# A change to a kernel

A Trainium2 kernel in raw Bass. Each change is traced through the code before it is run; then its result is given, and at the end why.

## The inputs

From the reference program:

~~~python
D_MODEL = 1024
BATCH = 1
SEQ = 512
DEPTH = 1
DEC_BATCH = 8
DEC_SEQ = 1
PAST_LEN = 4096
PAGE_SIZE = 128
ATT_GROUPS = ((128, 1), (512, 4), (2048, 16))
HEADS_PER_GROUP = 4
HEAD_DIM = 64
N_ATT_GROUPS = len(ATT_GROUPS)
N_ATT_HEADS = N_ATT_GROUPS * HEADS_PER_GROUP
ATT_OUT = HEADS_PER_GROUP * HEAD_DIM
QKV_GROUP = 3 * ATT_OUT
Q_BLOCK = 128
SSM_WIDTH = D_MODEL // 2
SSM_GROUP_CH = 16
SSM_GROUPS = SSM_WIDTH // SSM_GROUP_CH
SSM_STATE = 64
DT_MIN = 1e-3
DT_MAX = 1e-1
MEM_TOKENS = 256
MEM_HEADS = 4
MEM_HEAD_DIM = D_MODEL // 8
MEM_WIDTH = MEM_HEADS * MEM_HEAD_DIM
N_BRANCHES = 3
SSM_COL = N_ATT_GROUPS * QKV_GROUP
MEMQ_COL = SSM_COL + SSM_WIDTH
GATE_COL = MEMQ_COL + MEM_WIDTH
IN_COLS = GATE_COL + N_BRANCHES * D_MODEL
MOE_GROUPS = 4
EXPERTS_PER_GROUP = 8
N_EXPERTS = MOE_GROUPS * EXPERTS_PER_GROUP
TOP_K = 2
D_EXPERT = D_MODEL // 2
MOE_BLOCK = 128
RMS_EPS = 1e-6
kernel_name = 'hybrid_dilated_s5_hmoe_decode_step'
~~~

The reference program's inputs, by name, type and shape:

~~~text
x_prompt: float32 [1, 512, 1024]
x_sample: float32 [8, 1, 1024]
cache_swa0_k: float32 [1, 8, 128, 4, 64]
cache_swa0_v: float32 [1, 8, 128, 4, 64]
cache_swa1_k: float32 [1, 8, 512, 4, 64]
cache_swa1_v: float32 [1, 8, 512, 4, 64]
cache_swa2_k: float32 [1, 8, 2048, 4, 64]
cache_swa2_v: float32 [1, 8, 2048, 4, 64]
cache_mem_k: float32 [1, 8, 256, 4, 128]
cache_mem_v: float32 [1, 8, 256, 4, 128]
state_ssm_re: float32 [1, 8, 32, 64]
state_ssm_im: float32 [1, 8, 32, 64]
mem_prompt: float32 [1, 256, 1024]
norm1: float32 [1, 1024]
w_in: float32 [1, 1024, 6400]
lam_re: float32 [1, 32, 64]
lam_im: float32 [1, 32, 64]
log_dt: float32 [1, 32]
ssm_b_re: float32 [1, 32, 64, 16]
ssm_b_im: float32 [1, 32, 64, 16]
ssm_c_re: float32 [1, 32, 16, 64]
ssm_c_im: float32 [1, 32, 16, 64]
ssm_d: float32 [1, 512]
w_glu: float32 [1, 512, 512]
b_glu: float32 [1, 512]
w_att_out: float32 [1, 256, 1024]
w_ssm_out: float32 [1, 512, 1024]
w_mem_out: float32 [1, 512, 1024]
w_o: float32 [1, 1024, 1024]
norm_mem: float32 [1, 1024]
w_mk: float32 [1, 1024, 512]
w_mv: float32 [1, 1024, 512]
norm2: float32 [1, 1024]
w_grp: float32 [1, 1024, 4]
b_grp: float32 [1, 4]
w_exp: float32 [1, 1024, 32]
b_exp: float32 [1, 32]
w1: float32 [1, 32, 1024, 512]
w3: float32 [1, 32, 1024, 512]
w2: float32 [1, 32, 512, 1024]
norm_f: float32 [1024]
~~~

## The kernel

This version passes the check below. Parts that the changes do not touch are left out, as marked.

~~~python
from contextlib import ExitStack
import concourse.bass as bass
import numpy as np
from concourse import mybir
F32 = mybir.dt.float32
U32 = mybir.dt.uint32
I32 = mybir.dt.int32
ALU = mybir.AluOpType
ACT = mybir.ActivationFunctionType
AX = mybir.AxisListType.X
P = 128
D = 1024
KT = D // P
SEQ, NB = 512, 8
TOK = SEQ + NB
HALF = TOK // 2
NCLS = 4
WINDOWS = (128, 512, 2048)
DILS = (1, 4, 16)
NG, NH, DH = 3, 4, 64
ATT = NH * DH
SSMW, SG, SCH, SST = 512, 32, 16, 64
NJ = SG * SST // P
CH = 8
NCH = SEQ // CH
YC = NCH + NB
XC = YC + NB
LEVELS = 6
MEM, MH, MD = 256, 4, 128
NE, NGRP, EPG, FE = 32, 4, 8, 512
FT = FE // P
CAP = 64
MAXP = -(-TOK // CAP)
NT = 5
ROWS = (P, P, P, P, NB)
EPS = 1e-6
BIG = 1e30
ATT_SCALE = DH ** -0.5
MEM_SCALE = MD ** -0.5
TWO_PI = 2 * np.pi
ROUND = 1.5 * 2.0 ** 23
PI_A = 6.28125
PI_B = float(np.float32(np.floor((TWO_PI - PI_A) * 2 ** 22) / 2 ** 22))
PI_C = float(np.float32(TWO_PI - PI_A - PI_B))
T_QKV, T_MQ = 4, 22
N_PROJ, N_MEMT, N_GATE = 26, 8, 24
N_FIRST = N_PROJ + N_MEMT
KB = 256
XN = 13
PROJ = 30
RING = 83
S5 = 91
MK = 187
TOTAL_KB = 207
WBUF = (S5 + 48, S5)
CONSTS = (("ident", P), ("triu", P), ("ones", P), ("smask", CH), ("esel", NB), ("rev4", NGRP),
          ("rev32", NE), ("yrow", NE), ("slot", CAP), ("tokid", NT), ("valid", NT),
          ("passes", MAXP), ("decbias", NG * P), ("eps", 1))
NCONST = sum(n for _, n in CONSTS)
def slope(h):
    return float(2.0 ** (-8.0 * (h + 1) / (NG * NH)))
def wait_from(eng, s, n):
    if n > 0:
        eng.wait_ge(s, n)
def build(nc, t):
    with ExitStack() as ctx:
        arena = ctx.enter_context(nc.sbuf_tensor("arena", [P, TOTAL_KB * KB], F32))
        bank = ctx.enter_context(nc.psum_tensor("bank", [P, 8, 512], F32))
        gather_rows = ctx.enter_context(nc.sbuf_tensor("gather_rows", [CAP, NE], U32))
        gather_cur = ctx.enter_context(nc.sbuf_tensor("gather_cur", [CAP, 2], U32))
        y_rows = ctx.enter_context(nc.sbuf_tensor("y_rows", [P, 2, NT], U32))
        n_pass = ctx.enter_context(nc.sbuf_tensor("n_pass", [1, 1], I32))
        def sem(name):
            return ctx.enter_context(nc.semaphore(name))
        def view(lo, dims):
            n = int(np.prod(dims))
            assert lo + n <= TOTAL_KB * KB, (lo, dims)
            v = arena[:, lo:lo + n]
            if len(dims) > 1:
                names = "abcd"[:len(dims)]
                v = v.rearrange(f"p ({' '.join(names)}) -> p {' '.join(names)}",
                                **dict(zip(names, dims)))
            return v
        def at(kb, *dims):
            return view(int(round(kb * KB)), dims)
        top = [0]
        def keep(*dims):
            v = view(top[0], dims)
            top[0] += int(np.prod(dims))
            assert top[0] <= XN * KB
            return v
# ... lines 92 to 96 left out
        ident, ones, eps_ap = c["ident"], c["ones"], c["eps"]
# ... lines 98 to 151 left out
        pr = at(work + 3, 6 * P)
        prT = at(MK, 6 * P)
        pm = [at(work, MEM), at(work + 1, MEM)]
        pmT = [at(MK + 4, MEM), at(MK + 5, MEM)]
        slot_k = [at(PROJ + 40, NG, 2, P), at(PROJ + 47, NG, 2, P)]
        slot_mk = [at(PROJ + 43, MH, MEM), at(PROJ + 50, MH, MEM)]
# ... lines 158 to 169 left out
        w_att, w_ssm, w_mem = at(PROJ, 2, D), at(PROJ + 8, 4, D), at(PROJ + 24, 4, D)
        w_o = [at(XN, 4, D), at(MK, 4, D)]
        x_rows = at(PROJ + 40, NT, D)
        h_rows = at(PROJ, NT, D)
        hn_rows = at(PROJ + 20, NT, D)
        gain2 = at(MK + 16, D)
        gain_f = at(XN + 12, D)
        hnT = [at(XN, KT, P), at(XN + 4, KT, P)]
        rtop = [0]
        def rt(*dims):
            v = view((PROJ + 40) * KB + rtop[0], dims)
            rtop[0] += int(np.prod(dims))
            assert rtop[0] <= 12 * KB
            return v
# ... lines 184 to 188 left out
        mtok = [rt(NT, NE), rt(NT, NE)]
        chosen, count, over = rt(NT, NE), rt(NE), rt(MAXP)
        slotk = [rt(NT), rt(NT)]
        gatek = [rt(NT), rt(NT)]
        row0 = [rt(NT), rt(NT)]
        inpass = [rt(NT), rt(NT)]
        gate_now = [rt(NT), rt(NT)]
        row_now = [rt(NT), rt(NT)]
        hot = [rt(NT, CAP), rt(NT, CAP)]
        wb = [(at(b, KT, FE), at(b + 16, KT, FE), at(b + 32, FT, D)) for b in WBUF]
        xg = [at(MK, D), at(MK + 4, D)]
        xgT = [at(MK + 8, KT, CAP), at(MK + 10, KT, CAP)]
        hT = [at(MK + 12, FT, CAP), at(MK + 13, FT, CAP)]
        sg = [at(MK + 14, FT, CAP), at(MK + 15, FT, CAP)]
        y_sb = [at(XN, D), at(XN + 4, D)]
        yk = [[at(PROJ + 20 + 8 * b + 4 * k, D) for k in range(2)] for b in range(2)]
        fin = [at(PROJ + 52 + 4 * b, D) for b in range(2)]
        names = ("cst", "ssmp", "x", "mem", "win0", "win1", "small", "wglu", "dist0", "kdec0", "kdec1",
                 "vdec0", "vdec1", "wout", "wo", "xr", "gain2", "gainf", "dt", "lrdt", "trig", "sq", "ss",
                 "rms", "xn", "mn", "tile", "evac", "vchain", "achain", "cplx", "job", "jobfree", "toep",
                 "ucomb", "sprev", "states", "yadd", "z", "ssm", "krows", "kout", "krest", "out", "S", "T", "nmax",
                 "exp", "pn", "PT", "ptc", "O", "oc", "gevac", "mS", "mnmax", "mexp", "mpn", "mPT", "mptc",
                 "mO", "moc", "dprod", "dkdone", "dcopy", "drow", "dnmax", "dexp", "dpd", "dback", "dbackc",
                 "dvdone", "doc", "Pj", "Pfree", "merged", "wo_mm", "h", "hss", "hrms", "hn", "hnout", "ht",
                 "hnT", "lg", "gmax", "gexp", "chosen", "rank", "rtab", "npass", "hot", "idxmm", "idx", "xg0",
                 "xg1", "cur", "xt", "xc", "gu", "sg", "hT", "y", "yc", "yo0", "yo1", "w13_0", "w13_1", "w2_0",
                 "w2_1", "yk0", "yk1", "fsum", "fadd", "yrow", "fss", "frms", "fin", "fout0", "fout1")
        s = {n: sem("s_" + n) for n in names + ("held",)}
        block = ctx.enter_context(nc.Block())
        class Jobs:
            def __init__(self):
                self.n = 0
            def take_pe(self, pe):
                wait_from(pe, s["jobfree"], self.n - 3)
                self.n += 1
                return bank[:, 4 + (self.n - 1) % 4, :]
            def take_act(self, act):
                act.wait_ge(s["job"], self.n + 1)
                self.n += 1
                return bank[:, 4 + (self.n - 1) % 4, :]
        J_ST = NJ * 2 // 4
        J_K = SG // 4
        J_UC = 4 * CH // 4
        J_U = -(-SG // 6)
        J_X = 2 * 3
        J_Y = SG // 4
        J_YT = 4 * 2
        J_GLU = 4 * 2
        E_ST = J_ST
        E_K = E_ST + J_K
        E_UC = E_K + J_UC
        E_U = E_UC + J_U
        E_X = E_U + J_X
        E_Y = E_X + J_Y
        E_YT = E_Y + J_YT
        E_GLU = E_YT + J_GLU
        J_KV = NG * 2 * NCLS
        E_KV = E_GLU + J_KV
        E_KVD = E_KV + NG
        E_MEM = E_KVD + 4
        KV = [(g, kv, r) for g in range(NG) for kv in (0, 1) for r in range(NCLS)]
        @block.sync
        def _(sp):
            sp.dma_start(ssm_in, t["ssm_in"]).then_inc(s["ssmp"], 16)
            sp.dma_start(xn, t["xT"]).then_inc(s["x"], 16)
            sp.dma_start(cst, t["consts"]).then_inc(s["cst"], 16)
            with sp.Fori(0, (N_FIRST + N_GATE) // 2) as i2:
                for u in range(2):
                    sp.wait_ge(s["tile"], i2 * 2 + (u + 1))
                    sp.dma_start(ring[u], t["w_stream"][bass.ds(i2 * 2 + u, 1)].rearrange(
                        "o p k c -> (o p) k c")).then_inc(s[f"win{u}"], 16)
            sp.wait_ge(s["moc"], 4 * MH)
            for b in range(2):
# ... lines 262 to 280 left out
            sp.dma_start(w_o[0], t["w_o"][:, 0:4, :]).then_inc(s["wo"], 16)
            sp.wait_ge(s["krest"], 16 * (2 * NG + 2))
            sp.dma_start(w_o[1], t["w_o"][:, 4:8, :]).then_inc(s["wo"], 16)
            sp.wait_ge(s["dvdone"], NB)
            for T in range(4):
                sp.dma_start(x_rows[:, T, :], t["x_prompt"].rearrange("(a r) c -> r a c", r=NCLS)[T]
                             ).then_inc(s["xr"], 16)
            sp.dma_start(x_rows[0:NB, 4, :], t["x_sample"]).then_inc(s["xr"], 16)
            sp.dma_start(gain2, t["norm2"].partition_broadcast(P)).then_inc(s["gain2"], 16)
            sp.wait_ge(s["wo_mm"], NT)
            sp.dma_start(gain_f, t["norm_f"].partition_broadcast(P)).then_inc(s["gainf"], 16)
            for T in range(NT):
                sp.wait_ge(s["hn"], T + 1)
                sp.dma_start(t["hn_dram"][T * P:T * P + ROWS[T], :], hn_rows[0:ROWS[T], T, :]
                             ).then_inc(s["hnout"], 16)
            sp.wait_ge(s["npass"], 1)
            n_p = sp.value_load(n_pass[0:1, 0:1], min_val=1, max_val=MAXP)
            with sp.Fori(0, n_p) as p:
                with sp.Fori(0, NE // 2) as e2:
                    for u in range(2):
                        w1, w3, w2 = wb[u]
                        e = e2 * 2 + u
                        for w, name in ((w1, "w1"), (w3, "w3")):
                            if name == "w1":
                                sp.wait_ge(s["gu"], p * NE + e2 * 2 + (u + 1))
                            sp.dma_start(w, t[name][bass.ds(e, 1)].rearrange(
                                "o (k p) f -> p (o k) f", p=P)).then_inc(s[f"w13_{u}"], 16)
                        sp.wait_ge(s["y"], p * NE + e2 * 2 + (u + 1))
                        sp.dma_start(w2, t["w2"][bass.ds(e, 1)].rearrange(
                            "o (f p) d -> p (o f) d", p=P)).then_inc(s[f"w2_{u}"], 16)
            for T in range(NT):
                sp.wait_ge(s["fin"], T + 1)
                if T < 4:
                    sp.dma_start(t["y_prompt"].rearrange("(a r) c -> r a c", r=NCLS)[T], fin[T % 2]
                                 ).then_inc(s[f"fout{T % 2}"], 16)
                else:
                    sp.dma_start(t["y_sample"], fin[T % 2][0:NB, :]).then_inc(s[f"fout{T % 2}"], 16)
            sp.wait_ge(s["fout0"], 3 * 16)
            sp.wait_ge(s["fout1"], 2 * 16)
        @block.gpsimd
        def _(pool):
# ... lines 322 to 328 left out
            pool.wait_ge(s["tile"], 2 + 2)
            with pool.Fori(0, NB) as b:
                for g in range(NG):
                    n = (WINDOWS[g] - 1) * ATT
                    for kv in "kv":
                        src = t[f"cache_swa{g}_{kv}"][bass.ds(b, 1)].rearrange("o m c -> o (m c)")
                        dst = t[f"sample_swa{g}_{kv}"][bass.ds(b, 1)].rearrange("o m c -> o (m c)")
                        pool.dma_start(dst[:, 0:n].rearrange("o (q x) -> (o q) x", q=16),
                                       src[:, ATT:ATT + n].rearrange("o (q x) -> (o q) x", q=16)
# ... lines 338 to 342 left out
            for k in range(CH):
                lo = (k % NCLS) * P + k // NCLS
                pool.tensor_copy(ucomb[:, :, k, 0:NCH], proj[:, 0:4, lo:lo + P - 1:2]).then_inc(s["ucomb"], 1)
            pool.tensor_copy(ucomb[:, :, 0, NCH:YC], proj[:, 0:4, SEQ:TOK]).then_inc(s["ucomb"], 1)
            pool.tensor_copy(ucomb[:, :, CH - 1, YC:XC], proj[:, 0:4, SEQ:TOK]).then_inc(s["ucomb"], 1)
# ... lines 348 to 372 left out
            pool.wait_ge(s["npass"], 1)
            n_p = pool.value_load(n_pass[0:1, 0:1], min_val=1, max_val=MAXP)
            with pool.Fori(0, n_p) as p:
                pool.wait_ge(s["idx"], p + 1)
                pool.sem_inc(s["held"], 1)
                with pool.Fori(0, NE // 2) as e2:
                    for u in range(2):
                        pool.wait_ge(s["xt"], p * NE + e2 * 2 + (u + 1))
                        pool.tensor_copy(gather_cur[:, u:u + 1], gather_rows[:, bass.ds(e2 * 2 + u, 1)]
                                         ).then_inc(s["cur"], 1)
                        pool.wait_ge(s["cur"], p * NE + e2 * 2 + (u + 1))
                        pool.sem_inc(s["held"], 1)
                        pool.indirect_dma_start(
                            out=xg[u][0:CAP, :], out_offset=None, in_=t["hn_dram"],
                            in_offset=bass.IndirectOffsetOnAxis(ap=gather_cur[:, u:u + 1], axis=0)
                        ).then_inc(s[f"xg{u}"], 16)
                for u in range(2):
                    pool.wait_ge(s[f"yo{u}"], p * (16 * NE // 2) + (16 * NE // 2 + 16))
                pool.wait_ge(s["yrow"], p * 2 + 2)
                for T in range(NT):
                    pool.wait_ge(s["fsum"], p * NT + (NT + T - 1 if T >= 2 else NT))
                    pool.sem_inc(s["held"], 1)
                    for k in range(2):
                        pool.indirect_dma_start(
                            out=yk[T % 2][k][0:ROWS[T], :], out_offset=None, in_=t["y_dram"],
                            in_offset=bass.IndirectOffsetOnAxis(ap=y_rows[0:ROWS[T], k, T:T + 1], axis=0)
                        ).then_inc(s[f"yk{T % 2}"], 16)
            pool.wait_ge(s["kout"], 16 * (2 * NG))
            pool.wait_ge(s["krest"], 16 * (2 * NG + 2))
            pool.wait_ge(s["out"], 16 * (2 + 2 * NG * NB))
        @block.tensor
        def _(pe):
            pe.sem_inc(s["tile"], 2)
            pe.sem_inc(s["gu"], 2)
            pe.sem_inc(s["y"], 2)
            pe.sem_inc(s["xt"], 2)
            pe.wait_ge(s["cst"], 16)
            for k in range(KT):
                pe.wait_ge(s["sq"], k + 1)
                for h in range(2):
                    last = pe.matmul(bank[:, h, 0:HALF], ones, sq[:, k, h * HALF:(h + 1) * HALF],
                                     start=k == 0, stop=k == KT - 1)
            last.then_inc(s["ss"], 1)
            for k in range(KT):
                pe.wait_ge(s["sq"], KT + k + 1)
                last = pe.matmul(bank[:, 6, 0:MEM], ones, sqm[:, k, :], start=k == 0, stop=k == KT - 1)
            last.then_inc(s["ss"], 1)
            pe.wait_ge(s["xn"], KT)
            with pe.Fori(0, N_PROJ // 2) as i2:
                for u in range(2):
                    pe.wait_ge(s[f"win{u}"], i2 * 16 + 16)
# ... lines 424 to 430 left out
            pe.wait_ge(s["mn"], KT)
            with pe.Fori(0, N_MEMT // 2) as i2:
                for u in range(2):
                    pe.wait_ge(s[f"win{u}"], i2 * 16 + 16 * (N_PROJ // 2 + 1))
# ... lines 435 to 441 left out
            for ri in range(2):
                for j4 in range(NJ // 4):
                    b = jobs.take_pe(pe)
                    for q in range(4):
                        last = pe.transpose(b[:, q * P:(q + 1) * P], ba[:, ri, j4 * 4 + q], ident)
                    last.then_inc(s["job"], 1)
            pe.wait_ge(s["cplx"], 2)
# ... lines 449 to 530 left out
            def gate_tile(i):
                wait_from(pe, s["gevac"], i)
                n = N_FIRST + i
                pe.wait_ge(s[f"win{n % 2}"], 16 * (n // 2 + 1))
                for k in range(KT):
                    for h in range(2):
                        last = pe.matmul(bank[:, h, 0:HALF], ring[n % 2][:, k, :],
                                         xn[:, k, h * HALF:(h + 1) * HALF], start=k == 0, stop=k == KT - 1)
                last.then_inc(s["tile"], 1)
            def scores(it):
                r, h = divmod(it, NH)
                o, q = 64 * (h % 2), h // 2
                wait_from(pe, s["T"], it)
                for g in range(NG):
                    keys = proj[o:o + 64, T_QKV + 6 * g + 2 + q, 0:SEQ] if g == 0 else \
                        proj[o:o + 64, T_QKV + 6 * g + 2 + q, r * P:(r + 1) * P]
                    out = bank[:, 2, :] if g == 0 else bank[:, 3, (g - 1) * P:g * P]
                    last = pe.matmul(out, proj[o:o + 64, T_QKV + 6 * g + q, r * P:(r + 1) * P], keys,
                                     start=True, stop=True)
                last.then_inc(s["S"], 1)
# ... lines 551 to 572 left out
            def mem_scores(it):
                r, h = divmod(it, MH)
                wait_from(pe, s["mexp"], it - 1)
                pe.matmul(bank[:, 2 + it % 2, 0:MEM], proj[:, T_MQ + h, r * P:(r + 1) * P], mkv[:, h, :],
                          start=True, stop=True).then_inc(s["mS"], 1)
# ... lines 578 to 673 left out
            pe.wait_ge(s["wo"], 32)
            pe.wait_ge(s["merged"], KT)
            for T in range(NT):
                if T == 4:
                    pe.wait_ge(s["h"], 1)
                b0 = (2 * T + 6) % 8
                for half in range(2):
                    for k in range(KT):
                        last = pe.matmul(bank[0:ROWS[T], b0 + half, :], gates[:, 3 * k, T * P:T * P + ROWS[T]],
                                         w_o[k // 4][:, k % 4, half * 512:(half + 1) * 512],
                                         start=k == 0, stop=k == KT - 1)
                last.then_inc(s["wo_mm"], 1)
            pe.wait_ge(s["h"], NT)
            for T in range(NT):
# ... lines 688 to 690 left out
                for k in range(KT):
                    last = pe.transpose(bank[:, 2 * (T % 2) + k // 4, k % 4 * P:k % 4 * P + n],
                                        hn_rows[0:n, T, k * P:(k + 1) * P], ident[0:n, 0:n])
                last.then_inc(s["ht"], 1)
                pe.wait_ge(s["hnT"], T + 1)
# ... lines 696 to 708 left out
            pe.wait_ge(s["npass"], 1)
            n_p = pe.value_load(n_pass[0:1, 0:1], min_val=1, max_val=MAXP)
            with pe.Fori(0, n_p) as p:
                pe.wait_ge(s["hot"], p + 1)
                for k in range(2):
                    for T in range(NT):
                        last = pe.matmul(bank[0:CAP, 7, 0:NE], hot[k][:, T, :], mtok[k][:, T, :],
                                         start=k == 0 and T == 0, stop=k == 1 and T == NT - 1)
                last.then_inc(s["idxmm"], 1)
                pe.wait_ge(s["idx"], p + 1)
                pe.sem_inc(s["held"], 1)
                with pe.Fori(0, NE // 2) as e2:
                    for u in range(2):
                        w1, w3, w2 = wb[u]
                        step = p * NE + e2 * 2
                        loads = p * (NE // 2) + e2
                        pe.wait_ge(s[f"xg{u}"], loads * 16 + 16)
                        pe.wait_ge(s["xc"], step + (u + 1))
                        pe.sem_inc(s["held"], 1)
                        for k in range(KT):
                            last = pe.transpose(bank[:, u, k * CAP:(k + 1) * CAP], xg[u][0:CAP, k * P:(k + 1) * P],
                                                ident[0:CAP, 0:CAP])
                        last.then_inc(s["xt"], 1)
                        pe.wait_ge(s["xc"], step + (u + 3))
                        pe.wait_ge(s["hT"], step + (u + 1))
                        pe.wait_ge(s[f"w13_{u}"], loads * 32 + 32)
                        for i, w in enumerate((w1, w3)):
                            for f in range(FT):
                                for k in range(KT):
                                    lo = (i * FT + f) * CAP
                                    last = pe.matmul(bank[:, 2 + u, lo:lo + CAP], w[:, k, f * P:(f + 1) * P],
                                                     xgT[u][:, k, :], start=k == 0, stop=k == KT - 1)
                        last.then_inc(s["gu"], 1)
                        pe.wait_ge(s["hT"], step + (u + 3))
                        pe.wait_ge(s["yc"], step + (u + 1))
                        pe.wait_ge(s[f"w2_{u}"], loads * 16 + 16)
                        for half in range(2):
                            for f in range(FT):
                                last = pe.matmul(bank[0:CAP, 4 + 2 * u + half, :], hT[u][:, f, :],
                                                 w2[:, f, half * 512:(half + 1) * 512],
                                                 start=f == 0, stop=f == FT - 1)
                        last.then_inc(s["y"], 1)
                pe.wait_ge(s["yc"], p * NE + (NE + 2))
        @block.scalar
        def _(act):
            act.sem_inc(s["evac"], 2)
            act.sem_inc(s["yc"], 2)
            for u in range(2):
                act.sem_inc(s[f"yo{u}"], 16)
            act.wait_ge(s["ssmp"], 16)
            act.activation(par[:, 0], ssm_in[:, 2], ACT.Exp).then_inc(s["dt"], 1)
# ... lines 760 to 770 left out
            act.activation(rmsm, bank[:, 6, 0:MEM], ACT.Sqrt, bias=eps_ap, scale=1.0 / D).then_inc(s["rms"], 1)
            with act.Fori(0, N_PROJ // 2) as i2:
                for u in range(2):
                    act.wait_ge(s["tile"], i2 * 2 + (u + 3))
                    dst = proj[:, bass.ds(i2 * 2 + u, 1), :].rearrange("p o (h t) -> p (o h) t", h=2)
                    act.activation(dst, bank[:, 2 * u:2 * u + 2, 0:HALF], ACT.Copy).then_inc(s["evac"], 1)
            with act.Fori(0, N_MEMT // 2) as i2:
                for u in range(2):
                    act.wait_ge(s["tile"], i2 * 2 + (N_PROJ + u + 3))
                    act.activation(mkv[:, bass.ds(i2 * 2 + u, 1), :].rearrange("p o t -> p (o t)"),
                                   bank[:, 2 * u, 0:MEM], ACT.Copy).then_inc(s["evac"], 1)
            jobs = Jobs()
            for ri in range(2):
                for j4 in range(NJ // 4):
                    b = jobs.take_act(act)
                    act.activation(state_in[:, ri, j4 * 4:j4 * 4 + 4, :].rearrange("p a b -> p (a b)"), b, ACT.Copy
                                   ).then_inc(s["jobfree"], 1)
            for j4 in range(NJ // 4):
                for odd in range(2):
                    b = jobs.take_act(act)
                    act.activation(kern[:, odd, j4 * 4:j4 * 4 + 4, :].rearrange("p a b -> p (a b)"), b, ACT.Copy
                                   ).then_inc(s["jobfree"], 1)
            for ct in range(4):
# ... lines 794 to 842 left out
            for g, kv, r in KV:
# ... lines 844 to 846 left out
                dst = k_rows[g % 2][:, r, :] if kv == 0 else v_rows[:, g, r, :]
                act.activation(dst, b[:, 0:ATT], ACT.Copy).then_inc(s["jobfree"], 1)
                if r == NCLS - 1:
                    act.wait_ge(s["jobfree"], jobs.n)
# ... lines 851 to 857 left out
            for kv in (1, 0):
                for m in range(2):
                    b = jobs.take_act(act)
                    act.activation((mv_rows if kv else mk_rows)[:, m, :], b, ACT.Copy).then_inc(s["jobfree"], 1)
                act.wait_ge(s["jobfree"], jobs.n)
                act.sem_inc(s["krows"], 1)
            def gate_out(i):
                act.wait_ge(s["tile"], 2 + N_FIRST + i + 1)
                act.activation(gates[:, i, :].rearrange("p (h t) -> p h t", h=2), bank[:, 0:2, 0:HALF], ACT.Exp,
                               scale=-1.0).then_inc(s["gevac"], 1)
            act.wait_ge(s["kout"], 16 * (2 * NG))
            for it in range(NCLS * NH):
# ... lines 870 to 876 left out
                act.activation(prT[:, 0:512], bank[:, 4, :], ACT.Copy)
                act.activation(prT[:, 512:768], bank[:, 5, 0:256], ACT.Copy).then_inc(s["ptc"], 1)
            for it in range(NCLS * MH):
                act.wait_ge(s["mnmax"], it + 1)
# ... lines 881 to 889 left out
                wait_from(act, s["mO"], it - 1)
                act.activation(pmT[it % 2], bank[:, 4 + it % 2, 0:MEM], ACT.Copy).then_inc(s["mptc"], 1)
            act.wait_ge(s["dnmax"], 2)
            act.activation(dsc[0:64].rearrange("p a b -> p (a b)"), dsc[0:64].rearrange("p a b -> p (a b)"),
# ... lines 894 to 897 left out
            act.wait_ge(s["dback"], 1)
            act.activation(dpT.rearrange("p a b -> p (a b)"), bank[:, 4, 0:NG * 64], ACT.Copy).then_inc(s["dbackc"], 1)
            act.activation(dmT.rearrange("p a b -> p (a b)"), bank[:, 5, 0:64], ACT.Copy).then_inc(s["dbackc"], 1)
            act.activation(dpn[0:NB].rearrange("p a b -> p (a b)"), bank[0:NB, 7, 0:NG * 64], ACT.Copy
                           ).then_inc(s["dbackc"], 1)
            for T in range(NT):
# ... lines 904 to 912 left out
            for T in range(NT):
# ... lines 914 to 918 left out
                act.activation(hnT[T % 2][:, 0:4, 0:n],
                               bank[:, 2 * (T % 2), :].rearrange("p (k a) -> p k a", k=4)[:, :, 0:n], ACT.Copy)
                act.activation(hnT[T % 2][:, 4:8, 0:n],
                               bank[:, 2 * (T % 2) + 1, :].rearrange("p (k a) -> p k a", k=4)[:, :, 0:n],
                               ACT.Copy).then_inc(s["hnT"], 1)
            act.wait_ge(s["gmax"], 1)
            act.activation(ex4.rearrange("p a b -> p (a b)"), ex4.rearrange("p a b -> p (a b)"), ACT.Exp
                           ).then_inc(s["gexp"], 1)
            act.wait_ge(s["gmax"], 2)
            act.activation(r5[5], r5[4], ACT.Exp).then_inc(s["gexp"], 1)
            act.wait_ge(s["npass"], 1)
            act.wait_ge(s["lg"], NT)
            n_p = act.value_load(n_pass[0:1, 0:1], min_val=1, max_val=MAXP)
            with act.Fori(0, n_p) as p:
                with act.Fori(0, NE // 2) as e2:
                    for u in range(2):
                        step = p * NE + e2 * 2
                        act.wait_ge(s["gu"], step + (u + 3))
                        act.wait_ge(s["hT"], step + (u + 1))
                        act.activation(sg[u].rearrange("p a b -> p (a b)"), bank[:, 2 + u, 0:FT * CAP], ACT.Silu
                                       ).then_inc(s["sg"], 1)
                        act.wait_ge(s["y"], step + (u + 3))
                        act.wait_ge(s[f"yo{u}"], (p * (NE // 2) + e2) * 16 + 16)
                        for half in range(2):
                            last = act.activation(y_sb[u][0:CAP, half * 512:(half + 1) * 512],
                                                  bank[0:CAP, 4 + 2 * u + half, :], ACT.Copy)
                        last.then_inc(s["yc"], 1)
                        act.wait_ge(s["yc"], step + (u + 3))
                        act.wait_ge(s["fsum"], p * NT + NT)
                        act.dma_start(t["y_slots"][bass.ds(e2 * 2 + u, 1)].rearrange("a c d -> (a c) d"),
                                      y_sb[u][0:CAP, :]).then_inc(s[f"yo{u}"], 16)
            for T in range(NT):
                n = ROWS[T]
                act.wait_ge(s["fsum"], n_p * NT + (T + 1))
                if T >= 2:
                    act.wait_ge(s[f"fout{T % 2}"], 16 * (T // 2))
                act.activation(fin[T % 2][0:n, :], h_rows[0:n, T, :], ACT.Square,
                               accum_out=stat[0:n, 42 + T:43 + T]).then_inc(s["fss"], 1)
                act.wait_ge(s["fss"], T + 1)
                act.activation(stat[0:n, 47 + T:48 + T], stat[0:n, 42 + T:43 + T], ACT.Sqrt, bias=eps_ap[0:n],
                               scale=1.0 / D).then_inc(s["frms"], 1)
        @block.vector
        def _(dve):
            TT, TS, STT = dve.tensor_tensor, dve.tensor_scalar, dve.scalar_tensor_tensor
            chain = [0]
            def then(*ins):
                for i in ins:
                    i.then_inc(s["vchain"], 1)
                chain[0] += len(ins)
                dve.wait_ge(s["vchain"], chain[0])
            dve.sem_inc(s["xc"], 2)
            dve.sem_inc(s["hT"], 2)
            dve.sem_inc(s["fsum"], NT)
            lr, li, dt = ssm_in[:, 0], ssm_in[:, 1], par[:, 0]
            lrdt, mag, ang, red, s1, sh = (par[:, i] for i in range(1, 7))
            dve.wait_ge(s["ssmp"], 16)
            dve.wait_ge(s["dt"], 1)
            TT(lrdt, lr, dt, ALU.mult).then_inc(s["lrdt"], 1)
            then(TT(ang, li, dt, ALU.mult))
            kk = par[:, 7]
            then(TS(kk, ang, 1.0 / TWO_PI, ROUND, ALU.mult, ALU.add))
# ... lines 980 to 1029 left out
            def ri(x, *idx):
                return [x[(slice(None), i) + idx] for i in range(2)]
            def wide(x, axis, shape):
                return x.unsqueeze(axis).to_broadcast([P] + list(shape))
# ... lines 1034 to 1097 left out
            def o_copy(it):
                r, h = divmod(it, NH)
                o = 64 * (h % 2)
                dve.wait_ge(s["O"], it + 1)
                dve.tensor_copy(attT[o:o + 64, h // 2, r * P:(r + 1) * P], bank[o:o + 64, 6, 0:P]
                                ).then_inc(s["oc"], 1)
# ... lines 1104 to 1124 left out
            def mo_copy(it):
                r, h = divmod(it, MH)
                dve.wait_ge(s["mO"], it + 1)
                dve.tensor_copy(memT[:, h, r * P:(r + 1) * P], bank[:, 6 + it % 2, 0:P]).then_inc(s["moc"], 1)
# ... lines 1129 to 1146 left out
            for half in range(2):
                dve.tensor_copy(ds_k[:, :, half * 32:half * 32 + 16],
                                bank[:, 1 + half, 0:NG * 64].rearrange("p (g r) -> p g r", g=NG)
                                [:, :, half * 32:half * 32 + 16]).then_inc(s["dcopy"], 1)
            dve.tensor_copy(ds_m.rearrange("p a b -> p (a b)"), bank[:, 3, 0:64]).then_inc(s["dcopy"], 1)
            dve.wait_ge(s["drow"], 1)
# ... lines 1153 to 1168 left out
            for g in range(NG):
                TS(dpd[0:64, g, :], ident[0:64, 0:64], dsc[0:64, g, P:P + 1], None, ALU.mult).then_inc(s["dpd"], 1)
            dve.wait_ge(s["dvdone"], NB)
            dve.tensor_copy(attT[:, :, SEQ:TOK], bank[:, 6, 0:16].rearrange("p (q b) -> p q b", q=2)
# ... lines 1173 to 1175 left out
            for j in range(KT):
# ... lines 1177 to 1184 left out
                then(TT(gates[:, 3 * j, :], gates[:, 3 * j, :], gates[:, 3 * j + 1, :], ALU.add))
                TT(gates[:, 3 * j, :], gates[:, 3 * j, :], gates[:, 3 * j + 2, :], ALU.add).then_inc(s["merged"], 1)
            dve.wait_ge(s["xr"], 16 * NT)
            for T in range(NT):
# ... lines 1189 to 1209 left out
            def over5(x, n):
                return x.unsqueeze(1).to_broadcast([P, NT, n])
            def first_max(out, x, mx, key, rev, n, kbest):
                then(dve.tensor_reduce(mx, x, AX, ALU.max))
                then(TT(key, x, wide(mx, 2, (NT, n)), ALU.is_equal))
                then(TT(key, key, over5(rev, n), ALU.mult))
                then(dve.tensor_reduce(kbest, key, AX, ALU.max))
                then(TT(out, over5(rev, n), wide(kbest, 2, (NT, n)), ALU.is_equal))
# ... lines 1218 to 1251 left out
            dve.wait_ge(s["npass"], 1)
            n_p = dve.value_load(n_pass[0:1, 0:1], min_val=1, max_val=MAXP)
            with dve.Fori(0, n_p) as p:
                for k in range(2):
                    TT(hot[k], over5(c["slot"], CAP), wide(slotk[k], 2, (NT, CAP)), ALU.is_equal
                       ).then_inc(s["rtab"], 1)
                dve.wait_ge(s["rtab"], p * 12 + 2)
                dve.sem_inc(s["hot"], 1)
                for k in range(2):
                    dve.tensor_reduce(inpass[k], hot[k], AX, ALU.add).then_inc(s["rtab"], 1)
                    TT(row_now[k], row0[k], slotk[k], ALU.add).then_inc(s["rtab"], 1)
                dve.wait_ge(s["rtab"], p * 12 + 6)
                for k in range(2):
                    TT(row_now[k], row_now[k], inpass[k], ALU.mult).then_inc(s["rtab"], 1)
                    TT(gate_now[k], gatek[k], inpass[k], ALU.mult).then_inc(s["rtab"], 1)
                    TS(slotk[k], slotk[k], -float(CAP), None, ALU.add).then_inc(s["rtab"], 1)
                dve.wait_ge(s["rtab"], p * 12 + 12)
                for k in range(2):
                    dve.tensor_copy(y_rows[:, k, :], row_now[k]).then_inc(s["yrow"], 1)
                dve.wait_ge(s["idxmm"], p + 1)
                dve.tensor_copy(gather_rows[:, :], bank[0:CAP, 7, 0:NE]).then_inc(s["idx"], 1)
                with dve.Fori(0, NE // 2) as e2:
                    for u in range(2):
                        step = p * NE + e2 * 2
                        dve.wait_ge(s["xt"], step + (u + 3))
                        dve.wait_ge(s["gu"], step + (u + 1))
                        dve.tensor_copy(xgT[u].rearrange("p a b -> p (a b)"), bank[:, u, :]).then_inc(s["xc"], 1)
                        dve.wait_ge(s["sg"], step + (u + 1))
                        dve.wait_ge(s["y"], step + (u + 1))
                        TT(hT[u].rearrange("p a b -> p (a b)"), sg[u].rearrange("p a b -> p (a b)"),
                           bank[:, 2 + u, FT * CAP:2 * FT * CAP], ALU.mult).then_inc(s["hT"], 1)
                for T in range(NT):
                    n = ROWS[T]
                    per = 96 if T % 2 == 0 else 64
                    dve.wait_ge(s[f"yk{T % 2}"], p * per + 32 * (T // 2 + 1))
                    STT(out=h_rows[0:n, T, :], in0=yk[T % 2][0][0:n, :], scalar=gate_now[0][0:n, T:T + 1],
                        in1=h_rows[0:n, T, :], op0=ALU.mult, op1=ALU.add).then_inc(s["fadd"], 1)
                    dve.wait_ge(s["fadd"], p * NT + (T + 1))
                    STT(out=h_rows[0:n, T, :], in0=yk[T % 2][1][0:n, :], scalar=gate_now[1][0:n, T:T + 1],
                        in1=h_rows[0:n, T, :], op0=ALU.mult, op1=ALU.add).then_inc(s["fsum"], 1)
# ... lines 1292 to 1298 left out
def shape_constants():
    c = {}
    i = np.arange(P)
    c["ident"] = np.eye(P)
    c["triu"] = (i[:, None] < i[None, :])
    c["ones"] = np.ones((P, P))
# ... lines 1305 to 1310 left out
    c["rev4"] = np.tile(NGRP - np.arange(NGRP), (P, 1))
    c["rev32"] = np.tile(NE - np.arange(NE), (P, 1))
    c["yrow"] = np.tile(np.arange(NE) * CAP, (P, 1))
    c["slot"] = np.tile(np.arange(CAP), (P, 1))
    c["tokid"] = i[:, None] + P * np.arange(NT)[None, :]
    c["valid"] = c["tokid"] < TOK
    c["passes"] = np.tile(CAP * np.arange(MAXP), (P, 1))
# ... lines 1318 to 1337 left out
def kernel(**inputs):
# ... lines 1339 to 1342 left out
    def feat(w):
        return w.reshape(-1, P, w.shape[-1]).transpose(1, 0, 2)
    def states(x):
        lead = x.shape[:-2]
        y = x.reshape(lead + (NJ, P))
        return np.moveaxis(y, -1, 0)
# ... lines 1349 to 1391 left out
    for name, x in a.items():
        x = np.ascontiguousarray(x)
        arrays["in_" + name] = x
        t[name] = nc.dram_tensor("in_" + name, x.shape, F32, kind="ExternalInput").ap()
    for name, shape in outs.items():
        t[name] = nc.dram_tensor("out_" + name, shape, F32, kind="ExternalOutput").ap()
    t["hn_dram"] = nc.dram_tensor("hn_dram", (TOK, D), F32).ap()
    t["y_dram"] = nc.dram_tensor("y_dram", (NE * CAP, D), F32).ap()
# ... lines 1400 to 1403 left out
    def swa(kind, g, kv):
        x = o[f"{kind}_swa{g}_{kv}"]
        return x.reshape(1, 1 if kind == "prompt" else NB, -1, NH, DH)
    def st_p(i):
        return np.ascontiguousarray(o["st_prompt"][:, i].T).reshape(1, 1, SG, SST)
    def st_d(i):
        return np.ascontiguousarray(o["st_dec"][:, i].transpose(2, 1, 0)).reshape(1, NB, SG, SST)
# ... lines 1411 to 1417 left out
~~~

## The check

Each version is built for the chip and then run in the instruction-level simulator with its race detector on. The run must end, and the outputs must be finite and agree with the reference within bounds. A version can fail by a data race, a semaphore race, a deadlock, NaN or inf, wrong values, a read of memory that it has not written, or a refusal by the build. The simulator fills memory that was never written with NaN and refuses most reads of bytes that still belong to an earlier tile.

## Change 1, to the kernel above

~~~diff
--- before.py
+++ after.py
@@ -195,12 +195,13 @@
         gate_now = [rt(NT), rt(NT)]
         row_now = [rt(NT), rt(NT)]
         hot = [rt(NT, CAP), rt(NT, CAP)]
-        wb = [(at(b, KT, FE), at(b + 16, KT, FE), at(b + 32, FT, D)) for b in WBUF]
+        wb = [(at(b, 2, KT, FE), at(b + 32, 2, 2, D)) for b in WBUF]
         xg = [at(MK, D), at(MK + 4, D)]
         xgT = [at(MK + 8, KT, CAP), at(MK + 10, KT, CAP)]
-        hT = [at(MK + 12, FT, CAP), at(MK + 13, FT, CAP)]
-        sg = [at(MK + 14, FT, CAP), at(MK + 15, FT, CAP)]
-        y_sb = [at(XN, D), at(XN + 4, D)]
+        hT = [at(MK + 12, 2, P), at(MK + 13, 2, P)]
+        sg = [at(MK + 14, FE // 2), at(MK + 15, FE // 2)]
+        hidden = [at(MK + 16, FE // 2), at(MK + 17, FE // 2)]
+        y_sb = [at(XN, D // 2), at(XN + 2, D // 2)]
         yk = [[at(PROJ + 20 + 8 * b + 4 * k, D) for k in range(2)] for b in range(2)]
         fin = [at(PROJ + 52 + 4 * b, D) for b in range(2)]
         names = ("cst", "ssmp", "x", "mem", "win0", "win1", "small", "wglu", "dist0", "kdec0", "kdec1",
@@ -211,7 +212,7 @@
                  "mO", "moc", "dprod", "dkdone", "dcopy", "drow", "dnmax", "dexp", "dpd", "dback", "dbackc",
                  "dvdone", "doc", "Pj", "Pfree", "merged", "wo_mm", "h", "hss", "hrms", "hn", "hnout", "ht",
                  "hnT", "lg", "gmax", "gexp", "chosen", "rank", "rtab", "npass", "hot", "idxmm", "idx", "xg0",
-                 "xg1", "cur", "xt", "xc", "gu", "sg", "hT", "y", "yc", "yo0", "yo1", "w13_0", "w13_1", "w2_0",
+                 "xg1", "cur", "xt", "xc", "gu", "sg", "hid", "ht2", "hT", "y", "yc", "yo0", "yo1", "w13_0", "w13_1", "w2_0",
                  "w2_1", "yk0", "yk1", "fsum", "fadd", "yrow", "fss", "frms", "fin", "fout0", "fout1")
         s = {n: sem("s_" + n) for n in names + ("held",)}
         block = ctx.enter_context(nc.Block())
@@ -249,6 +250,15 @@
         KV = [(g, kv, r) for g in range(NG) for kv in (0, 1) for r in range(NCLS)]
         @block.sync
         def _(sp):
+            def load_expert(u, e, n):
+                w13, w2 = wb[u]
+                sp.wait_ge(s["gu"], n * 2 + 2)
+                for i, name in enumerate(("w1", "w3")):
+                    sp.dma_start(w13[:, i], t[name][bass.ds(e, 1)].rearrange(
+                        "o (p k) f -> p (o k) f", p=P)).then_inc(s[f"w13_{u}"], 16)
+                sp.wait_ge(s["y"], n * 2 + 2)
+                sp.dma_start(w2, t["w2"][bass.ds(e, 1)].rearrange(
+                    "o (q p j) d -> p (o q) j d", q=2, p=P)).then_inc(s[f"w2_{u}"], 16)
             sp.dma_start(ssm_in, t["ssm_in"]).then_inc(s["ssmp"], 16)
             sp.dma_start(xn, t["xT"]).then_inc(s["x"], 16)
             sp.dma_start(cst, t["consts"]).then_inc(s["cst"], 16)
@@ -287,27 +297,24 @@
                              ).then_inc(s["xr"], 16)
             sp.dma_start(x_rows[0:NB, 4, :], t["x_sample"]).then_inc(s["xr"], 16)
             sp.dma_start(gain2, t["norm2"].partition_broadcast(P)).then_inc(s["gain2"], 16)
+            sp.wait_ge(s["merged"], KT)
+            load_expert(0, 0, 0)
             sp.wait_ge(s["wo_mm"], NT)
+            load_expert(1, 1, 1)
             sp.dma_start(gain_f, t["norm_f"].partition_broadcast(P)).then_inc(s["gainf"], 16)
             for T in range(NT):
                 sp.wait_ge(s["hn"], T + 1)
                 sp.dma_start(t["hn_dram"][T * P:T * P + ROWS[T], :], hn_rows[0:ROWS[T], T, :]
                              ).then_inc(s["hnout"], 16)
+            with sp.Fori(0, NE // 2 - 1) as e2:
+                for u in range(2):
+                    load_expert(u, e2 * 2 + (u + 2), e2 * 2 + (u + 2))
             sp.wait_ge(s["npass"], 1)
             n_p = sp.value_load(n_pass[0:1, 0:1], min_val=1, max_val=MAXP)
-            with sp.Fori(0, n_p) as p:
+            with sp.Fori(1, n_p) as p:
                 with sp.Fori(0, NE // 2) as e2:
                     for u in range(2):
-                        w1, w3, w2 = wb[u]
-                        e = e2 * 2 + u
-                        for w, name in ((w1, "w1"), (w3, "w3")):
-                            if name == "w1":
-                                sp.wait_ge(s["gu"], p * NE + e2 * 2 + (u + 1))
-                            sp.dma_start(w, t[name][bass.ds(e, 1)].rearrange(
-                                "o (k p) f -> p (o k) f", p=P)).then_inc(s[f"w13_{u}"], 16)
-                        sp.wait_ge(s["y"], p * NE + e2 * 2 + (u + 1))
-                        sp.dma_start(w2, t["w2"][bass.ds(e, 1)].rearrange(
-                            "o (f p) d -> p (o f) d", p=P)).then_inc(s[f"w2_{u}"], 16)
+                        load_expert(u, e2 * 2 + u, p * NE + e2 * 2 + u)
             for T in range(NT):
                 sp.wait_ge(s["fin"], T + 1)
                 if T < 4:
@@ -403,9 +410,10 @@
         @block.tensor
         def _(pe):
             pe.sem_inc(s["tile"], 2)
-            pe.sem_inc(s["gu"], 2)
-            pe.sem_inc(s["y"], 2)
+            pe.sem_inc(s["gu"], 4)
+            pe.sem_inc(s["y"], 4)
             pe.sem_inc(s["xt"], 2)
+            pe.sem_inc(s["ht2"], 2)
             pe.wait_ge(s["cst"], 16)
             for k in range(KT):
                 pe.wait_ge(s["sq"], k + 1)
@@ -719,35 +727,42 @@
                 pe.sem_inc(s["held"], 1)
                 with pe.Fori(0, NE // 2) as e2:
                     for u in range(2):
-                        w1, w3, w2 = wb[u]
+                        w13, w2 = wb[u]
                         step = p * NE + e2 * 2
                         loads = p * (NE // 2) + e2
                         pe.wait_ge(s[f"xg{u}"], loads * 16 + 16)
                         pe.wait_ge(s["xc"], step + (u + 1))
                         pe.sem_inc(s["held"], 1)
                         for k in range(KT):
-                            last = pe.transpose(bank[:, u, k * CAP:(k + 1) * CAP], xg[u][0:CAP, k * P:(k + 1) * P],
+                            last = pe.transpose(bank[:, u, k * CAP:(k + 1) * CAP], xg[u][0:CAP, k:D:KT],
                                                 ident[0:CAP, 0:CAP])
                         last.then_inc(s["xt"], 1)
                         pe.wait_ge(s["xc"], step + (u + 3))
+                        pe.wait_ge(s["hid"], step + (u + 1))
+                        pe.wait_ge(s[f"w13_{u}"], loads * 32 + 32)
+                        for k in range(KT):
+                            for q in range(2):
+                                last = pe.matmul(bank[64 * q:64 * q + CAP, 2 + u, :].rearrange("p (i f) -> p i f", i=2),
+                                                 xgT[u][:, k, :], w13[:, :, k, q * FE // 2:(q + 1) * FE // 2],
+                                                 start=k == 0, stop=k == KT - 1)
+                                if k == KT - 1:
+                                    last.then_inc(s["gu"], 1)
                         pe.wait_ge(s["hT"], step + (u + 1))
-                        pe.wait_ge(s[f"w13_{u}"], loads * 32 + 32)
-                        for i, w in enumerate((w1, w3)):
-                            for f in range(FT):
-                                for k in range(KT):
-                                    lo = (i * FT + f) * CAP
-                                    last = pe.matmul(bank[:, 2 + u, lo:lo + CAP], w[:, k, f * P:(f + 1) * P],
-                                                     xgT[u][:, k, :], start=k == 0, stop=k == KT - 1)
-                        last.then_inc(s["gu"], 1)
+                        pe.wait_ge(s["hid"], step + (u + 3))
+                        for j in range(2):
+                            last = pe.transpose(bank[:, 4 + u, j * P:(j + 1) * P], hidden[u][:, j:FE // 2:2], ident)
+                        last.then_inc(s["ht2"], 1)
                         pe.wait_ge(s["hT"], step + (u + 3))
                         pe.wait_ge(s["yc"], step + (u + 1))
                         pe.wait_ge(s[f"w2_{u}"], loads * 16 + 16)
-                        for half in range(2):
-                            for f in range(FT):
-                                last = pe.matmul(bank[0:CAP, 4 + 2 * u + half, :], hT[u][:, f, :],
-                                                 w2[:, f, half * 512:(half + 1) * 512],
+                        for f in range(FT):
+                            for q in range(2):
+                                last = pe.matmul(bank[64 * q:64 * q + CAP, 6 + u, :],
+                                                 hT[u][:, f % 2, f // 2 * CAP:(f // 2 + 1) * CAP],
+                                                 w2[:, f // 2, f % 2, q * 512:(q + 1) * 512],
                                                  start=f == 0, stop=f == FT - 1)
-                        last.then_inc(s["y"], 1)
+                                if f == FT - 1:
+                                    last.then_inc(s["y"], 1)
                 pe.wait_ge(s["yc"], p * NE + (NE + 2))
         @block.scalar
         def _(act):
@@ -933,20 +948,16 @@
                 with act.Fori(0, NE // 2) as e2:
                     for u in range(2):
                         step = p * NE + e2 * 2
-                        act.wait_ge(s["gu"], step + (u + 3))
-                        act.wait_ge(s["hT"], step + (u + 1))
-                        act.activation(sg[u].rearrange("p a b -> p (a b)"), bank[:, 2 + u, 0:FT * CAP], ACT.Silu
-                                       ).then_inc(s["sg"], 1)
-                        act.wait_ge(s["y"], step + (u + 3))
+                        act.wait_ge(s["gu"], p * (2 * NE) + e2 * 4 + (2 * u + 6))
+                        act.wait_ge(s["hid"], step + (u + 1))
+                        act.activation(sg[u], bank[:, 2 + u, 0:FE // 2], ACT.Silu).then_inc(s["sg"], 1)
+                        act.wait_ge(s["y"], p * (2 * NE) + e2 * 4 + (2 * u + 6))
                         act.wait_ge(s[f"yo{u}"], (p * (NE // 2) + e2) * 16 + 16)
-                        for half in range(2):
-                            last = act.activation(y_sb[u][0:CAP, half * 512:(half + 1) * 512],
-                                                  bank[0:CAP, 4 + 2 * u + half, :], ACT.Copy)
-                        last.then_inc(s["yc"], 1)
+                        act.activation(y_sb[u], bank[:, 6 + u, :], ACT.Copy).then_inc(s["yc"], 1)
                         act.wait_ge(s["yc"], step + (u + 3))
                         act.wait_ge(s["fsum"], p * NT + NT)
-                        act.dma_start(t["y_slots"][bass.ds(e2 * 2 + u, 1)].rearrange("a c d -> (a c) d"),
-                                      y_sb[u][0:CAP, :]).then_inc(s[f"yo{u}"], 16)
+                        act.dma_start(t["y_slots"][bass.ds(e2 * 2 + u, 1)].rearrange(
+                            "a c (q d) -> (a q) c d", q=2), y_sb[u]).then_inc(s[f"yo{u}"], 16)
             for T in range(NT):
                 n = ROWS[T]
                 act.wait_ge(s["fsum"], n_p * NT + (T + 1))
@@ -967,6 +978,7 @@
                 chain[0] += len(ins)
                 dve.wait_ge(s["vchain"], chain[0])
             dve.sem_inc(s["xc"], 2)
+            dve.sem_inc(s["hid"], 2)
             dve.sem_inc(s["hT"], 2)
             dve.sem_inc(s["fsum"], NT)
             lr, li, dt = ssm_in[:, 0], ssm_in[:, 1], par[:, 0]
@@ -1274,12 +1286,15 @@
                     for u in range(2):
                         step = p * NE + e2 * 2
                         dve.wait_ge(s["xt"], step + (u + 3))
-                        dve.wait_ge(s["gu"], step + (u + 1))
+                        dve.wait_ge(s["gu"], p * (2 * NE) + e2 * 4 + (2 * u + 2))
                         dve.tensor_copy(xgT[u].rearrange("p a b -> p (a b)"), bank[:, u, :]).then_inc(s["xc"], 1)
                         dve.wait_ge(s["sg"], step + (u + 1))
-                        dve.wait_ge(s["y"], step + (u + 1))
-                        TT(hT[u].rearrange("p a b -> p (a b)"), sg[u].rearrange("p a b -> p (a b)"),
-                           bank[:, 2 + u, FT * CAP:2 * FT * CAP], ALU.mult).then_inc(s["hT"], 1)
+                        dve.wait_ge(s["ht2"], step + (u + 1))
+                        TT(hidden[u], sg[u], bank[:, 2 + u, FE // 2:FE], ALU.mult).then_inc(s["hid"], 1)
+                        dve.wait_ge(s["ht2"], step + (u + 3))
+                        dve.wait_ge(s["y"], p * (2 * NE) + e2 * 4 + (2 * u + 2))
+                        dve.tensor_copy(hT[u].rearrange("p a b -> p (a b)"), bank[:, 4 + u, 0:2 * P]
+                                        ).then_inc(s["hT"], 1)
                 for T in range(NT):
                     n = ROWS[T]
                     per = 96 if T % 2 == 0 else 64
~~~

### Trace

1. Hunks in order.
- Views: `wb[u]` becomes `w13` (2,KT,FE) and `w2` (2,2,D). `hT`, `sg` and `y_sb` are reshaped, and `hidden` is new at MK+16 and MK+17. Semaphores `hid` and `ht2` are new.
- SP: `load_expert`; expert 0 loads after `merged`, expert 1 after `wo_mm`, 2..31 in a 15-trip loop ahead of `npass`, later passes in `Fori(1, n_p)`.
- PE: `gu` and `y` are seeded with 4, `ht2` with 2. The xg transpose is strided. Gate/up goes to bank 2+u in two partition halves, the hidden transpose to bank 4+u, y to bank 6+u.
- ACT: new counts, one `y_sb` copy, new store pattern.
- DVE: seeds `hid`; multiply into `hidden`; copy into `hT`.

2. Sizes. `w13` is 2*8*512 = 8192 floats, 32 KiB. `w2` is 4096 floats, 16 KiB at b+32. The buffers are 139..187 and 91..139. `hT` is 256 floats, and `sg` and `hidden` are 256 each, 1 KiB apart. `hidden` covers 203..205, inside the 207 limit. `y_sb` is 512 floats each at 13..15 and 15..17. None overlaps another in the expert phase: `xg` 187..195, `xgT` 195..199, `hT` 199..201, `sg` 201..203.

3. Does `hidden` land on something live? `gain2` is 203..207 and serves the hn stage. The first `hidden` write comes after DVE's `npass` and `sg` waits, and routing needs hn, so the gain's use is over. `y_sb` overlays `hnT` and `w_o[0]`; ACT waits `s["lg"], NT` before its loop.

4. Does the early load of expert 0 overwrite live data? It fills 139..187 after `merged` >= 8. Where `gates` lies is left out. If it starts at S5, tile i starts 2080*i bytes after 91 KiB, and tile 23 ends at 49920 bytes, 768 bytes into 139. The output projection reads only tiles 3k, up to 21, ending at 45760 bytes, below 139. Tiles 22 and 23 are read by the merge whose last add increments `merged`. That fits. Expert 1 fills 91..139 only after `s["wo_mm"], NT`. Other occupants of the region are in unseen lines, so this stays a residual doubt.

5. Can SP block itself? `merged` depends on branch weights that SP queues earlier, and `wo` and `xr` are queued too. Later `sp.wait_ge(s["hn"], T + 1)` needs only compute and loads that SP has queued before it. The loop for n = 2..31 precedes SP's own `npass` wait, but the other engines read `n_pass` themselves, so experts run without SP passing it.

6. Load counts. `gu` after expert m is 4+2(m+1) = 2m+6. Load n waits for 2n+2: n=0 for 2, n=1 for 4, both met by the seed; n=2 for 6, expert 0 finished; n=31 for 64, expert 29 finished. `y` is the same. Pass 1 starts at n=32, value 66, expert 30. All waits are even, and PE alone increments. PE waits `w13_u` for loads*32+32, two DMAs per load, and the next load on u is issued only after that consumption, so no increment of a later load fills the count.

7. With n_p = 1, `Fori(1, n_p)` has no trips. The printed lines do not show a zero-trip loop in the passing code. A loop that tests its bound first skips it; how `Fori` lowers is not shown, so nothing is charged against it beyond doubt.

8. Weight layout. `"o (p k) f -> p (o k) f"` puts row 8p+k on partition p. The transpose reads `xg[u][0:CAP, k:D:KT]`, columns k+8p, 128 of them. These agree. Is (o k) mergeable, with o stride 524288 and 8*512 = 4096? The size-1 o makes it so, as the cache copy `"o (q x) -> (o q) x"` on a sliced row already needs. For w2, row q*256+2p+j sits at `w2[p,q,j]`.

9. Gate/up matmul. lhsT is [128,64], rhs [128,2,256], out [64,2,256]: 512 fp32, one bank. Output starts at partition 0 or 64, both legal column tiles. Does the second `start` clear the first group's bits? The Trainium skill's PSUM page bounds the clear to the bank × quadrants written: 0-1 and 2-3 are disjoint. It also permits different column tiles in one bank at the same time. `q * FE // 2` gives 0 and 256.

10. Silu and multiply. ACT waits `gu` 2n+6: n=0 6, n=17 40, n=31 68. The formula e2*4+2u+6 gives 8*4+2+6 = 40 for n=17. `hid` >= n+1 means multiply n-2 has read `sg[u]`. DVE waits `sg` n+1, so ACT and DVE reads of bank 2+u are ordered. PE rewrites that bank for n+2 after `hid` >= n+3, the multiply of n. All 128 partitions are written, by q=0 and q=1.

11. Hidden transpose. `hidden[u][:, j:256:2]` is [128,128]. Out partition p is f = 2p+j, column 64q+c. PE waits `hid` n+3 for data and `hT` n+1 for bank 4+u. DVE rewrites `hidden[u]` after `ht2` n+1, the transpose of n-2. The copy waits `ht2` n+3 and `y` 2n+2, which frees `hT[u]`.

12. y matmul. lhsT `hT[:, f%2, (f//2)*64...]` is j=f%2, q=f//2, and `w2[:, f//2, f%2, ...]` has the same rows. PE waits `hT` n+3 and `yc` n+1. Bank 7 is also the index bank: PE waits `idx` p+1 before experts and `yc` p*NE+34 at pass end. ACT copies after `y` 2n+6, `yo` guarding `y_sb[u]`.

13. Store. The source is [128,512], partition 64q+c; the destination is [2,64,512] ordered q, c, d. Flattened orders match and counts are 65536 each. Would the builder refuse different ranks? No printed line has such a pair, and the Trainium skill does not say it is illegal. The SBUF side steps partitions in dim 0 only. This is the main build doubt. `yo` still rises 16 per store and the `fsum` wait is kept.

14. Cycle check for one expert: PE xt, DVE xc, PE gu, ACT sg, DVE hid, PE ht2, DVE hT, PE y, ACT yc. Each waits on an earlier link or on expert n-2, and DVE's order xc, hid, hT matches. `xgT[u]` is rewritten after `gu` 2n+2, expert n-2. No cycle appears.

15. Weighing. No certain fault was met. The riskiest new access is the load of expert 0 over 139..187 while the projection still runs, closed by `sp.wait_ge(s["merged"], KT)` as far as printed lines show. Next are the store's unequal ranks and the possible empty loop. The forecast is a pass.

Verdict before the run: it passes the check (chance of passing: 77 in 100).

### Result

The version deadlocked.

~~~text
DeadlockException: Deadlock detected!
simulate(): machine quiescent with 14 timeline(s) still parked — deadlock:
  The program has branches, so an instruction said to be still to come may never run.
  Core 0: SP is stuck at I-5078 (FusedRegOps, just before kernel.py:257): s_gu (Sem199) is 68 and must be >= 70. Everything found on this core that adds to it has run; PE I-3005 (Matmult, kernel.py:745) is the last in program order.
  Core 0: ACT is stuck at I-3789 (Activation, kernel.py:966): s_f
~~~

## Trying a fix

Line 257 follows `sp.wait_ge(s["gu"], n * 2 + 2)`, so SP's 70 means n = 34. SP's 68 is the seed of 4 plus two increments for 32 experts: PE finished exactly one pass. ACT is at the final Square, past its pass loop; its message is cut at `s_f`, likely `fout0`, which SP has yet to raise. Hence n_p = 1, yet SP entered `with sp.Fori(1, n_p) as p`: the body ran with equal bounds. Loads 32 and 33 passed at 66 and 68, and load 34 had no expert 32 to wait for. Step 7 raised this doubt and dismissed it. A repair can give SP only loops with at least one trip. Rotating the loads does so, since load 2 waits for expert 0 anyway; no other printed loop can be empty.

~~~diff
--- before.py
+++ after.py
@@ -307,13 +307,12 @@
                 sp.dma_start(t["hn_dram"][T * P:T * P + ROWS[T], :], hn_rows[0:ROWS[T], T, :]
                              ).then_inc(s["hnout"], 16)
-            with sp.Fori(0, NE // 2 - 1) as e2:
-                for u in range(2):
-                    load_expert(u, e2 * 2 + (u + 2), e2 * 2 + (u + 2))
             sp.wait_ge(s["npass"], 1)
             n_p = sp.value_load(n_pass[0:1, 0:1], min_val=1, max_val=MAXP)
-            with sp.Fori(1, n_p) as p:
-                with sp.Fori(0, NE // 2) as e2:
+            with sp.Fori(0, n_p) as p:
+                with sp.Fori(0, NE // 2 - 1) as e2:
                     for u in range(2):
-                        load_expert(u, e2 * 2 + u, p * NE + e2 * 2 + u)
+                        load_expert(u, e2 * 2 + (u + 2), p * NE + e2 * 2 + (u + 2))
+                for u in range(2):
+                    load_expert(u, u, p * NE + (NE + u))
             for T in range(NT):
                 sp.wait_ge(s["fin"], T + 1)
@@ -325,4 +324,7 @@
             sp.wait_ge(s["fout0"], 3 * 16)
             sp.wait_ge(s["fout1"], 2 * 16)
+            for u in range(2):
+                sp.wait_ge(s[f"w13_{u}"], n_p * (16 * NE) + 32)
+                sp.wait_ge(s[f"w2_{u}"], n_p * (8 * NE) + 16)
         @block.gpsimd
         def _(pool):
~~~

SP now runs n_p passes, at least one, each with 15 trips for experts 2 to 31 and two loads for the next pass. After one pass the last loads wait for 66 and 68, both reached. They are unused after the last pass and fill only 91..187, clear of the final sums. The closing counts are 512 + 32 and 256 + 16. Remaining risks are the unseen occupants under the early loads and wrong values that the deadlock hid. Chance of passing: 85 in 100.

The patched version passed the check.

The run confirms that SP no longer parks and that the outputs agree; the patched version was not run on a chip. The patch cures the fault. It gives up SP's load of experts 2 to 31 ahead of `npass`, though load 2 already waited for expert 0, and it adds one unused load each of experts 0 and 1 after the last pass. The closing `w13` and `w2` waits were not tested alone.

## Why change 1 failed

The rule is that this `Fori` runs its body once before any bound test stops it. The printed code does not state it; the stop in a load that only a second pass could release shows it. The passing kernel was protected because its loops on the pass count began at 0 and `value_load` gives `min_val=1`.

A chip would be harmed too (not run there). As built, the stream waits for a count that nothing adds, and the Trainium skill's page on debugging hangs lists unsatisfiable semaphore waits as a cause.

The trace in hindsight. Step 7 is the wrong one. It took `Fori(1, n_p)` to have no trips at `n_p` = 1, then closed with "nothing is charged against it beyond doubt". It took no account of what one unwanted trip would do.

Both clues, `min_val=1` and the start at 0, were printed. Among the printed loops on `n_p`, the change made the first that could be empty.

Running that trip needed only step 6's numbers, which hold: 66 for n = 32, and 2n + 2 for the two loads after it, against what expert 31 leaves on `gu`. Step 5 asked whether SP can block itself but stopped before this loop. Step 14 found no cycle among the compute engines and left SP's tail out.

Step 15 still named the possible empty loop as a doubt but ranked it behind the store's unequal ranks. The patched version keeps that store and passes, so that doubt did not materialise.

To carry over. When a change makes a runtime-bounded `Fori` whose two bounds can be equal, as by peeling the first trip and starting at 1, take the smallest bound that `min_val` allows. Then trace one unwanted trip of the body, its waits and its writes, unless the loop is arranged so that it always has a trip to run.
